# A change to a kernel

A Trainium2 kernel in raw Bass. Each change is traced through the code before it is run; then its result is given, and at the end why.

## The inputs

From the reference program:

~~~python
D_MODEL = 1024
BATCH = 1
SEQ = 512
DEPTH = 2
GRID_W = 64
CTX_LEN = 256
N_EVEN = (DEPTH + 1) // 2
N_ODD = DEPTH // 2
EPS = 1e-6
ROPE_BASE = 10000.0
RET_HEADS = 4
RET_DK = 128
RET_DV = 128
RET_CHUNK = 128
RET_QK = RET_HEADS * RET_DK
RET_VW = RET_HEADS * RET_DV
LRU_WIDTH = 512
LRU_BLOCKS = 8
LRU_BLOCK = LRU_WIDTH // LRU_BLOCKS
LRU_CONV = 4
LRU_C = 8.0
AB_SPLITS = (RET_QK, 2 * RET_QK, 2 * RET_QK + RET_VW, 2 * RET_QK + 2 * RET_VW,
             2 * RET_QK + 2 * RET_VW + LRU_WIDTH)
AB_IN = 2 * RET_QK + 2 * RET_VW + 2 * LRU_WIDTH
AB_MIX = RET_VW + LRU_WIDTH
MLA_HEADS = 16
MLA_NOPE = 64
MLA_ROPE = 32
MLA_V = 64
MLA_Q_RANK = 384
MLA_KV_RANK = 256
MLA_IN = MLA_Q_RANK + MLA_KV_RANK + MLA_ROPE
MLA_Q_BLOCK = 128
MLA_SCALE = (MLA_NOPE + MLA_ROPE) ** -0.5
MOE_GROUPS = 4
MOE_PER_GROUP = 8
MOE_EXPERTS = MOE_GROUPS * MOE_PER_GROUP
MOE_TOPK = 2
MOE_HIDDEN = 512
MOE_BLOCK = 128
kernel_name = 'hybrid_retention_rglru_mla_hmoe_dit'
~~~

The reference program's inputs, by name, type and shape:

~~~text
x: float32 [1, 512, 1024]
c: float32 [1, 1024]
ctx: float32 [1, 256, 1024]
c_ctx: float32 [1024]
ada_w: float32 [2, 1024, 6144]
ada_b: float32 [2, 6144]
norm_g: float32 [2, 2, 1024]
ab_w_in: float32 [1, 1024, 3072]
ab_w_out: float32 [1, 1024, 1024]
ret_decay_logit: float32 [1, 2, 4]
lru_conv_w: float32 [1, 4, 512]
lru_conv_b: float32 [1, 512]
lru_gate_w: float32 [1, 2, 2, 8, 64, 64]
lru_gate_b: float32 [1, 2, 2, 512]
lru_lambda: float32 [1, 2, 512]
mla_w_in: float32 [1, 1024, 672]
mla_q_norm_g: float32 [1, 384]
mla_kv_norm_g: float32 [1, 256]
mla_w_uq: float32 [1, 384, 1536]
mla_w_ukv: float32 [1, 256, 2048]
mla_w_out: float32 [1, 1024, 1024]
moe_group_w: float32 [2, 1024, 4]
moe_group_b: float32 [2, 4]
moe_expert_w: float32 [2, 1024, 32]
moe_expert_b: float32 [2, 32]
moe_w_gate: float32 [2, 32, 1024, 512]
moe_w_up: float32 [2, 32, 1024, 512]
moe_w_down: float32 [2, 32, 512, 1024]
final_norm_g: float32 [1024]
~~~

## The kernel

This version passes the check below. Parts that the changes do not touch are left out, as marked.

~~~python
import math
from contextlib import ExitStack
import numpy as np
import concourse.bass as bass
from concourse import mybir
F32 = mybir.dt.float32
I32 = mybir.dt.int32
ALU = mybir.AluOpType
ACT = mybir.ActivationFunctionType
AX = mybir.AxisListType.X
P = 128
DM = 1024
# ... lines 13 to 15 left out
DEPTH = 2
KD = DM // P
# ... lines 18 to 29 left out
AH, NOPE, ROPE, VD = 16, 64, 32, 64
QR, KVR = 384, 256
MLA_SCALE = (NOPE + ROPE) ** -0.5
G, EPG = 4, 8
E = G * EPG
HID = 512
HT_N = HID // P
CAP = P
ROUTES = G + E
# ... lines 39 to 41 left out
    def __init__(self, eng, sem, base=0):
        self.eng, self.sem, self.n = eng, sem, base
# ... lines 44 to 53 left out
class Scope:
# ... lines 55 to 67 left out
    def sb(self, name, shape, dt=F32, side=None):
        return self.stack.enter_context(self.nc.sbuf_tensor(f"{self.tag}_{name}", shape, dt, side=side))
    def ps(self, name, shape, dt=F32):
        return self.stack.enter_context(self.nc.psum_tensor(f"{self.tag}_{name}", shape, dt))
    def sem(self, name):
        self.sems.append(self.nc.alloc_semaphore(f"{self.tag}_{name}"))
        return self.sems[-1]
# ... lines 75 to 77 left out
    V = nc.vector
# ... lines 79 to 84 left out
def constants(nc, c, pool, zeroed, made):
    nc.gpsimd.memset(c.ident[:], 0.0).then_inc(zeroed, 1)
# ... lines 87 to 106 left out
        self.nc, self.c, self.a, self.t0, self.x_ready, self.T = nc, c, a, t0, x_ready, NT - t0
        T = self.T
# ... lines 109 to 130 left out
class NormRoute(RowNorm):
# ... lines 132 to 137 left out
        S = len(self.streams)
# ... lines 139 to 145 left out
        self.cols = sb("ncols", [P, S, KD])
        self.part = sb("npart", [P, S, ROUTES])
        self.bias = sb("nbias", [P, S, ROUTES])
        self.m_ready, self.m_done, self.scaled, self.h_done, self.tr_done, self.ev_act, self.ev_dve = (
            s.sem(n) for n in ("norm_m_ready", "norm_m_done", "norm_scaled", "norm_h_done", "norm_tr_done", "norm_ev_act", "norm_ev_dve"))
# ... lines 151 to 156 left out
    def load(self, sp):
        a, layer = self.a, self.layer
        sp.dma_start(self.g[:], a["norm_g"][layer, self.sub:self.sub + 1, :]
                     .to_broadcast([P, DM])).then_inc(self.g_ready, 16)
        for st in self.streams:
            sp.dma_start(self.mb[:, st].rearrange("p r n -> p (r n)"),
                         self.c.mods[st, layer:layer + 1, self.sub * 3 * DM:(self.sub * 3 + 2) * DM]
                         .to_broadcast([P, 2 * DM])).then_inc(self.m_ready, 16)
        for st in self.streams:
            sp.dma_start(self.cols[:, st], self.c.mods[st, layer, self.sub * 3 * DM:(self.sub * 3 + 1) * DM]
                         .rearrange("(p k) -> p k", k=KD)).then_inc(self.cols_ready, 16)
        for part, name in ((slice(0, G), "moe_group"), (slice(G, ROUTES), "moe_expert")):
# ... lines 169 to 171 left out
            sp.dma_start(self.rb[:, part], a[name + "_b"][layer:layer + 1, :].to_broadcast([P, n])).then_inc(self.rw_ready, 16)
    def prepare(self, dve, link, eps=True):
        V = self.nc.vector
        S = len(self.streams)
# ... lines 176 to 179 left out
        for st in self.streams:
# ... lines 181 to 183 left out
        for st in self.streams:
# ... lines 185 to 193 left out
    def take_bias(self, dve):
        S = len(self.streams)
        dve.wait_ge(self.bias_sum, 1)
        dve.wait_ge(self.rw_ready, 64)
        self.nc.vector.tensor_tensor(self.bias[:], self.bps.rearrange("p (s n) -> p s n", s=S),
                                     self.rb[:, None, :].to_broadcast([P, S, ROUTES]), ALU.add).then_inc(self.bias_done, 1)
    def scale(self, dve, t, half):
        cols = slice(half * 512, (half + 1) * 512)
# ... lines 202 to 205 left out
        self.nc.vector.tensor_tensor(self.h[:, t % self.HB, cols], self.c.X[:, self.t0 + t, cols],
                                     self.mb[:, self.stream(t), 1, cols], ALU.mult).then_inc(self.scaled, 1)
    def shift(self, dve, t, cols=slice(0, DM)):
# ... lines 209 to 216 left out
    def transpose(self, pe, t, half):
        pe.wait_ge(self.scaled, 2 * t + half + 1)
        if t >= 1:
            pe.wait_ge(self.ev_dve if half else self.ev_act, t)
        for j in range(4):
            k = 4 * half + j
            last = self.nc.tensor.transpose(self.tp[half][:, j, :], self.h[:, t % self.HB, k * P:(k + 1) * P],
                                            self.c.ident[:])
        last.then_inc(self.tr_done, 1)
    def first_half(self, act, t):
# ... lines 227 to 229 left out
        self.nc.scalar.copy(self.hT[:, 0:4, self.columns(t)], self.tp[0][:]).then_inc(self.ev_act, 1)
# ... lines 231 to 235 left out
    def logits(self, pe, t):
# ... lines 237 to 240 left out
        pe.wait_ge(self.ev_act, t + 1)
# ... lines 242 to 253 left out
    T = norm.T
# ... lines 255 to 273 left out
    T = norm.T
# ... lines 275 to 299 left out
def ab_project(nc, c, a, k, hT, rows, u, yT, space, gw, rest):
    with Scope(nc, "abp") as s:
        S = 2
# ... lines 303 to 308 left out
        NL = NB + 2 * LT
        laid = s.sb("laid", [NL, P])
# ... lines 311 to 317 left out
        R, I = ([RI[:, (2 * n + i) * TOK:(2 * n + i + 1) * TOK] for i in range(2)] for n in range(2))
# ... lines 319 to 333 left out
        ORDER = (2, 1, 4, 5, 3)
# ... lines 335 to 407 left out
        def load_bias(eng, r, buf, ready):
            l, cols = ada_columns(r)
            for st in range(2):
                eng.dma_start(bias_rows(buf, st), a["ada_b"][l, cols].rearrange("(j n) -> j n", n=512)).then_inc(ready, 16)
        @block.sync
        def _(sp):
# ... lines 414 to 417 left out
            def ada_chunk(r, kk, buf, ready):
                l, cols = ada_columns(r)
                sp.dma_start(buf, a["ada_w"][l, :, cols].rearrange("(p k) n -> p k n", k=KD)[:, kk, :]).then_inc(ready, 16)
# ... lines 421 to 426 left out
            def clear_slots(b):
                lo = 0 if b >= E else P // 8
                sp.dma_start(c.ys[b * P + lo:(b + 1) * P, :].rearrange("p (a n) -> p a n", a=4),
                             zero[lo:, None, :].to_broadcast([P - lo, 4, DM // 4])).then_inc(z_stored, 16)
# ... lines 431 to 451 left out
            for i in range(len(groups)):
# ... lines 453 to 474 left out
                if i in OUT_AT:
                    n = OUT_AT[i]
                    l, cols = ada_columns(ORDER[n])
# ... lines 478 to 486 left out
        def _(pool):
# ... lines 488 to 500 left out
            pool.wait_ge(ev_act, C)
# ... lines 502 to 511 left out
            for n, (b, lo) in enumerate((b, lo) for b in range(2) for lo in (0, L2)):
                pool.wait_ge(ev_act, C + (b + 1) * NT)
# ... lines 514 to 524 left out
        def _(pe):
# ... lines 526 to 541 left out
            def x_transposes(t):
                pe.wait_ge(scaled, t + 1)
                for half in range(2):
# ... lines 545 to 550 left out
                    last.then_inc(tr, 1)
# ... lines 552 to 554 left out
            nc.tensor.transpose(laid_cols, laid[:], c.ident[0:NL, 0:NL]).then_inc(laid_tr, 1)
# ... lines 556 to 567 left out
            for i, (b, what) in enumerate(groups):
# ... lines 569 to 571 left out
                if i >= RB:
                    pe.wait_ge(ev_act, i - RB + 1)
# ... lines 574 to 609 left out
        def _(act):
            act.dma_start(craw[:, 0, :], a["c"][0].rearrange("(p k) -> p k", k=KD)).then_inc(c_ready, 16)
            act.dma_start(craw[:, 1, :], a["c_ctx"].rearrange("(p k) -> p k", k=KD)).then_inc(c_ready, 16)
            act.dma_start(laid[0:NG, :], a["norm_g"][0, 0].rearrange("(k p) -> k p", p=P)).then_inc(p_ready, 16)
            act.dma_start(laid[NG:NW, :], a["lru_conv_w"][0].rearrange("t (c p) -> (t c) p", p=P)).then_inc(p_ready, 16)
            act.dma_start(laid[NW:NC, :], a["lru_conv_b"][0].rearrange("(c p) -> c p", p=P)).then_inc(p_ready, 16)
            act.dma_start(laid[NC:NB, :], a["lru_gate_b"][0].rearrange("d g (c p) -> (d g c) p", p=P)).then_inc(p_ready, 16)
            act.dma_start(laid[NB:NL, :], a["lru_lambda"][0].rearrange("d (c p) -> (d c) p", p=P)).then_inc(p_ready, 16)
# ... lines 618 to 630 left out
            for t in range(NT):
                act.wait_ge(tr, 2 * t + 1)
# ... lines 633 to 642 left out
            for i in range(C):
# ... lines 644 to 648 left out
                channels_out(nc.scalar.copy, i).then_inc(ev_act, 1)
            act.wait_ge(cols_set, 3)
            act.wait_ge(n4_done, 1)
            def row_groups(lo, hi):
                for i in range(C + lo, C + hi):
                    b, t = groups[i]
                    act.wait_ge(mm, i + 1)
                    if b == 1:
                        nc.scalar.mul(rows[:, b, t, :], ps[i % RB][:], RD ** -0.5).then_inc(ev_act, 1)
                    else:
                        nc.scalar.copy(rows[:, b, t, :], ps[i % RB][:]).then_inc(ev_act, 1)
# ... lines 660 to 680 left out
        def _(dve):
# ... lines 682 to 716 left out
            for n, lo in enumerate((0, NT // 2)):
                cols = slice(lo, lo + NT // 2)
                dve.wait_ge(root_done, n + 1)
                refined_rsqrt(nc, link, rstd[:, cols], root[:, cols], ms[:, cols], tmp[:, cols])
                for t in range(lo, lo + NT // 2):
                    if t >= 2:
                        dve.wait_ge(tr, 2 * (t - 2) + 2)
                    V.tensor_scalar(xn[t % 2], c.X[:, t, :], rstd[:, t:t + 1], None, ALU.mult).then_inc(scaled, 1)
                    if t >= 1:
                        dve.wait_ge(tr, 2 * (t - 1) + 2)
                        V.tensor_copy(hT[:, 4:8, (t - 1) * P:t * P],
                                      xps[2 * ((t - 1) % 2) + 1].rearrange("p (n m) -> p n m", m=P)).then_inc(tr_dve, 1)
            dve.wait_ge(tr, 2 * NT)
# ... lines 730 to 735 left out
            cols = mod_cols.rearrange("p n (j r) -> p r j n", r=32)
            V.tensor_copy(shift[:].rearrange("p s (j n) -> p s j n", j=2), cols[:, 0:2, 0:2, :]).then_inc(mod_ready, 1)
# ... lines 738 to 754 left out
            for ct in range(LT):
                dve.wait_ge(ev_act, 2 * ct + 2)
# ... lines 757 to 803 left out
def small_tables(nc, a, k, s, lam, take, dm):
# ... lines 805 to 809 left out
    ready, io, e_in, e_out, chain, lg_ready, xi_done, dm_done, dcols = (
        s.sem(n) for n in ("ready", "io", "e_in", "e_out", "tchain", "lg_ready", "xi_done", "dm_done", "dcols"))
    masked, tables_done = s.sem("masked"), s.sem("tables_done")
    def sync(sp):
        sp.dma_start(z[:, 0:2 * RH], a["ret_decay_logit"].rearrange("o d h -> o (d h)")
                     .to_broadcast([P, 2 * RH])).then_inc(ready, 16)
# ... lines 816 to 832 left out
        link = Chain(dve, chain)
        V = nc.vector
# ... lines 835 to 853 left out
        link(V.scalar_tensor_tensor(out=k.sp[:], in0=acc[:], scalar=2.0, in1=z[:], op0=ALU.mult, op1=ALU.add))
# ... lines 855 to 875 left out
def retention(nc, c, a, k, rows, qT, kT, w, w_ready, ms):
    ORDER = (list(range(NT)), list(range(CT))[::-1] + list(range(CT, NT))[::-1])
    with Scope(nc, "ret") as s:
        vz = [s.sb(f"vz{d}", [P, RH, RD]) for d in range(2)]
        st = s.sb("st", [P, 2, NT, RH, RD])
# ... lines 881 to 886 left out
        (trq, trk, evq, evk, vz_done, u_done, st_done, sc, sc_ev, o_done, o_ev, qx_done,
         chain, squared, tail) = (s.sem(n) for n in (
# ... lines 889 to 897 left out
        def _(pool):
            for n in range(NT - 1):
                for d in range(2):
# ... lines 901 to 903 left out
                    nc.gpsimd.tensor_tensor(vz[d][:], v_t[:, t].rearrange("p (h e) -> p h e", h=RH),
                                            k.zeta[:, d, :, None].to_broadcast([P, RH, RD]), ALU.mult).then_inc(vz_done, 1)
# ... lines 906 to 909 left out
        def _(pe):
            def transposes(t):
                for x, ps, ev, tr in ((q_t, tq, evq, trq), (k_t, tk, evk, trk)):
# ... lines 913 to 916 left out
                    last.then_inc(tr, 1)
# ... lines 918 to 965 left out
        def _(dve):
            link = Chain(dve, chain)
            V = nc.vector
            def sum_squares(t):
                dve.wait_ge(squared, t + 1)
                V.tensor_reduce(ms[:, t * RH:(t + 1) * RH], rows[:, 1, t].rearrange("p (h e) -> p h e", e=RD),
                                AX, ALU.add).then_inc(tail, 1)
# ... lines 973 to 995 left out
def ab_output(nc, c, a, room, rows, yT, w, w_ready, ms, ew):
    with Scope(nc, "abo") as s:
# ... lines 998 to 1001 left out
        spare = carve(c.lg[:].rearrange("p t n -> p (t n)"))
# ... lines 1003 to 1005 left out
        chain, root_done, r_done, tr, tr_ev, mm, x_done, gate_ready = (
            s.sem(n) for n in ("chain", "root_done", "r_done", "tr", "tr_ev", "mm", "x_done", "gate_ready"))
        logits = tp[0][:].rearrange("p h n -> p (h n)")[:, 0:NT * ROUTES].rearrange("p (t n) -> p t n", t=NT)
        side = tp[1][:].rearrange("p h n -> p (h n)")
        place = carve(room)
# ... lines 1011 to 1022 left out
        norm = NormRoute(nc, c, a, s, 0, 1, 0, lambda eng, n: eng.wait_ge(x_done, n + 1), c.h_rows,
# ... lines 1024 to 1038 left out
        def _(act):
            act.wait_ge(norm.eps_set, 1)
            nc.scalar.activation(root[:], ms[:], ACT.Sqrt, scale=1.0 / RD, bias=norm.eps[:]).then_inc(root_done, 1)
            for t in range(NT):
                act.wait_ge(tr, t + 1)
# ... lines 1044 to 1046 left out
        def _(dve):
# ... lines 1048 to 1059 left out
            dve.wait_ge(gate_ready, 32)
            mixer_out(norm, dve, link, lambda t, half: add_gated(nc, dve, link, c, gate, t, half, 0, ps, tmp, mm, x_done))
        @block.tensor
        def _(pe):
            def recurrent(n):
                t, half = divmod(n, 2)
                if n >= 4:
                    pe.wait_ge(x_done, n - 3)
# ... lines 1068 to 1089 left out
            for t in range(NT):
# ... lines 1091 to 1095 left out
                last.then_inc(tr, 1)
# ... lines 1097 to 1110 left out
def add_gated(nc, dve, link, c, gate, t, half, t0, ps, tmp, mm, x_done):
    st = 1 if t0 + t < CT else 0
    n = 2 * t + half
    cols = slice(half * 512, (half + 1) * 512)
    dve.wait_ge(mm, n + 1)
    link(nc.vector.tensor_tensor(tmp[n % 2][:], ps[n % len(ps)][:], gate[:, st, cols], ALU.mult))
    nc.vector.tensor_tensor(c.X[:, t0 + t, cols], c.X[:, t0 + t, cols], tmp[n % 2][:], ALU.add).then_inc(x_done, 1)
    dve.wait_ge(x_done, n + 1)
def load_gates(sp, c, gate, ready, layer, sub, streams):
    for st in range(streams):
        sp.dma_start(gate[:, st], c.mods[st, layer:layer + 1, (sub * 3 + 2) * DM:(sub * 3 + 3) * DM]
                     .to_broadcast([P, DM])).then_inc(ready, 16)
PIECE = KD * HID
# ... lines 1124 to 1145 left out
def mla_inputs(nc, c, a, hT, k):
# ... lines 1147 to 1150 left out
    with Scope(nc, "mlain") as s:
# ... lines 1152 to 1166 left out
        g_ready, mm, sq, root_done, chain, pchain, rows_done, tr, tr_ev, set_, rot, kr_done, cq_out = (s.sem(n) for n in (
            "g_ready", "mm", "sq", "root_done", "chain", "pchain", "rows_done", "tr", "tr_ev", "set", "rot", "kr_done", "cq_out"))
        evs = [s.sem("ev_act"), s.sem("ev_dve")]
# ... lines 1170 to 1225 left out
        def _(pe):
# ... lines 1227 to 1255 left out
            def turned(n, columns):
# ... lines 1257 to 1261 left out
                last.then_inc(tr, 1)
# ... lines 1263 to 1299 left out
        def _(dve):
# ... lines 1301 to 1307 left out
            def inverse(n, lo, hi, width):
                cols = slice(lo, hi)
# ... lines 1310 to 1332 left out
            for t in range(NT):
                dve.wait_ge(tr, t + 1)
# ... lines 1335 to 1343 left out
            for t in range(L):
                dve.wait_ge(tr, NT + t + 1)
                V.tensor_tensor(k.cqT[:, :, t * P:(t + 1) * P], tp[(NT + t) % 2][:, 0:QR // P, :],
                                g[:, 0:QR // P, None].to_broadcast([P, QR // P, P]), ALU.mult).then_inc(tr_ev, 1)
            for i in range(V_END + 1, len(groups), 2):
                evict(i)
def attention(nc, c, a, k):
# ... lines 1351 to 1358 left out
    with Scope(nc, "att") as s:
# ... lines 1360 to 1368 left out
        sc_done, mx, ex, inv_done, scaled, tr, ev_a, ev_d, pv_done, o_done = (
            s.sem(n) for n in ("sc_done", "mx", "ex", "inv_done", "scaled", "tr", "ev_a", "ev_d", "pv_done", "o_done"))
        block = s.block()
        def place(n):
            h, t = UNITS[n]
            return pT[n // 4 % 2][:, h % 2, :, (t % 2) * P:(t % 2 + 1) * P]
        @block.sync
        def _(sp):
# ... lines 1377 to 1379 left out
            sp.wait_ge(k.gate_ready, 32)
        @block.tensor
        def _(pe):
            def scores(n):
                h, t = UNITS[n]
                if n >= 2:
                    pe.wait_ge(ex, n - 1)
# ... lines 1387 to 1406 left out
            for n in range(N):
# ... lines 1408 to 1410 left out
                for b, ev in ((0, ev_a), (1, ev_d)):
                    if n >= 1:
                        pe.wait_ge(ev, n)
                    for i in range(3):
                        kt = 3 * b + i
                        last = nc.tensor.transpose(tp[b][:, i, :], pr[n % R][:, kt * P:(kt + 1) * P], c.ident[:])
                    last.then_inc(tr, 1)
# ... lines 1418 to 1422 left out
        def _(act):
            def evict(n):
                if n >= 8 and n % 4 == 0:
                    act.wait_ge(pv_done, n // 4 - 1)
                act.wait_ge(tr, 2 * n + 1)
                nc.scalar.copy(place(n)[:, 0:3, :], tp[0][:]).then_inc(ev_a, 1)
# ... lines 1429 to 1432 left out
            for n in range(N):
                act.wait_ge(mx, n + 1)
                if n >= R:
                    act.wait_ge(tr, 2 * (n - R) + 2)
                nc.scalar.activation(pr[n % R].rearrange("p (b m) -> p b m", b=2), sc[n % 2][:, :, 0:HALF], ACT.Exp, bias=nmax[:, n % R:n % R + 1],
                                     accum_out=tot[:, n % R:n % R + 1]).then_inc(ex, 1)
# ... lines 1439 to 1446 left out
        def _(dve):
            V = nc.vector
            def maximum(n):
                dve.wait_ge(sc_done, n + 1)
                if n >= R:
                    dve.wait_ge(ex, n - R + 1)
                V.tensor_reduce(nmax[:, n % R:n % R + 1], sc[n % 2][:, :, 0:HALF], mybir.AxisListType.XY,
                                ALU.max, negate=True).then_inc(mx, 1)
            def scale(n):
                i = slice(n % R, n % R + 1)
                dve.wait_ge(ex, n + 1)
                V.reciprocal(inv[:, i], tot[:, i]).then_inc(inv_done, 1)
                dve.wait_ge(inv_done, n + 1)
                V.tensor_scalar(pr[n % R], pr[n % R], inv[:, i], None, ALU.mult).then_inc(scaled, 1)
            def evict(n):
                if n >= 8 and n % 4 == 0:
                    dve.wait_ge(pv_done, n // 4 - 1)
                dve.wait_ge(tr, 2 * n + 2)
                V.tensor_copy(place(n)[:, 3:6, :], tp[1][:]).then_inc(ev_d, 1)
# ... lines 1466 to 1473 left out
def mla_output(nc, c, a, k, ew):
    L = NT - CT
    with Scope(nc, "mlao") as s:
# ... lines 1477 to 1480 left out
        mm, x_done, chain = (s.sem(n) for n in ("mm", "x_done", "chain"))
        logits = s.ps("logits", [P, L, ROUTES])[:]
        side = s.ps("side", [P, ROUTES])[:]
        spare = carve(k.QT[:, AH // 2:].rearrange("p h n -> p (h n)"))
# ... lines 1485 to 1487 left out
        homes = {"nmb": spare, "nh": spare, "ng": turned, "njunk": turned}
        def home(name, shape):
            if name == "nmb":
                return spare(name, [P, math.prod(shape[1:])]).rearrange("p (s r n) -> p s r n", s=1, r=2)
# ... lines 1492 to 1494 left out
        norm = NormRoute(nc, c, a, s, 1, 1, CT, lambda eng, n: eng.wait_ge(x_done, n + 1), c.h_rows, ew.h_stored,
                         home, logits, side, hT, L)
# ... lines 1497 to 1504 left out
        def _(pe):
# ... lines 1506 to 1514 left out
            for n in range(2 * L):
                t, half = divmod(n, 2)
                if n >= 4:
                    pe.wait_ge(x_done, n - 3)
# ... lines 1519 to 1532 left out
        def _(dve):
            link = Chain(dve, chain)
            norm.prepare(dve, link)
            mixer_out(norm, dve, link, lambda t, half: add_gated(nc, dve, link, c, k.gate, t, half, CT, ps, tmp, mm, x_done))
def mla_buffers(c, s, land, w_in):
    k = Box()
    k.held = Scope(s.nc, "mlakv").__enter__()
    k.KT = k.held.sb("KT", [P, AH, TOK], side="right")
    k.w_in, k.w_in_ready = w_in, c.w_in_ready
    k.pieces = [land[:, i * PIECE:(i + 1) * PIECE] for i in range(6)]
    k.room = land[:, 6 * PIECE:]
    low = carve(land[:, 0:2 * PIECE])
    k.V = low("V", [P, NT, AH * VD])
    k.ckT = low("ckT", [P, KVR // P, TOK])
    k.kr = low("kr", [P, NT, ROPE])
    k.joining = land[:, 2 * PIECE:6 * PIECE]
    k.QT = land[:, 2 * PIECE:4 * PIECE].rearrange("p (h n) -> p h n", h=AH)
    k.wo = land[:, 4 * PIECE:6 * PIECE].rearrange("p (k n) -> p k n", k=KD)
    high = carve(land[:, 4 * PIECE:])
    k.wq = high("wq", [P, QR // P, AH * (NOPE + ROPE)])
    k.wkv = high("wkv", [P, KVR // P, AH * (NOPE + VD)])
    k.cqT = high("cqT", [P, QR // P, SEQ])
    k.gate = high("gate", [P, 1 * DM]).rearrange("p (o n) -> p o n", o=1)
    k.kv = k.cqT.rearrange("p c n -> p (c n)").rearrange("p (t n) -> p t n", t=NT)
    k.rstd = s.sb("rstd", [P, NT])
# ... lines 1558 to 1563 stand in the diff
        k.gate_ready, k.heads_ready, k.wo_ready = (s.sem(n) for n in ("gate_ready", "heads_ready", "wo_ready"))
        k.q = c.hT[:].rearrange("p k n -> p (k n)").rearrange("p (t n) -> p t n", t=L)
        mla_inputs(nc, c, a, c.hT, k)
        attention(nc, c, a, k)
        k.held.__exit__(None, None, None)
        ew = ExpertWeights(nc, a, 1, [("g", 0), ("u", 0), ("d", 0)], [("g", 1, k.pieces[0]), ("u", 1, k.pieces[1])],
                           [("d", 1, k.pieces[2]), ("g", 2, k.pieces[4]), ("u", 2, k.pieces[5])], ("d", 2, k.pieces[3]), k.room)
# ... lines 1571 to 1583 left out
        def index(out, pattern, base, mult=0):
# ... lines 1585 to 1592 left out
def routing(nc, c, layer, t0, r, s, take, take_low, banks, idx0):
    T = NT - t0
# ... lines 1595 to 1602 left out
    both = take("both", [P, T, E])
# ... lines 1604 to 1617 left out
    pps, cps = (b[:, 0:T * E].rearrange("p (t e) -> p t e", t=T) for b in banks[0:2])
    lps = banks[2][:, 0:NB]
    first_ps = banks[4][:, 0:1]
    m_done, pos_done, chain, first_hot_done, first_sum, first_listed, hots_done, list_done, counted, listed = (
        s.sem(n) for n in ("m_done", "pos_done", "rchain", "first_hot_done", "first_sum", "first_listed", "hots_done",
                           "list_done", "counted", "listed"))
    def tensor(pe):
        def turn_over(n):
            for _ in range(n):
                nc.tensor.matmul(banks[3], c.ident[:], c.X[:, NT - 1, 0:banks[3].shape[1]], start=True, stop=True)
        turn_over(4)
        pe.wait_ge(m_done, 1)
        nc.tensor.matmul(pps, c.before[:], both, start=True, stop=(T == 1))
        for j in range(1, T):
            nc.tensor.matmul(pps[:, j:, :], c.ones[:], both[:, 0:T - j, :], start=False, stop=(j == T - 1))
        nc.tensor.matmul(cps, c.ones[:], both, start=True, stop=True).then_inc(pos_done, 1)
# ... lines 1634 to 1644 left out
    def vector(dve, products_read):
        link = Chain(dve, chain)
        V = nc.vector
# ... lines 1648 to 1650 left out
        def first_hot(out, vals, top, order, tmp, best, n):
            link(V.tensor_reduce(top[:, :, 0], vals, AX, ALU.max))
            link(V.tensor_tensor(tmp, vals, top.to_broadcast([P, T, n]), ALU.is_equal))
            link(V.tensor_tensor(tmp, tmp, order[:, None, :].to_broadcast([P, T, n]), ALU.mult))
            link(V.tensor_reduce(best[:, :, 0], tmp, AX, ALU.max))
            link(V.tensor_tensor(out, tmp, best.to_broadcast([P, T, n]), ALU.is_equal))
        gtop, best, e1, e2, wt = t1
        first_hot(g4[0], gl, gtop, iog, g4[1], best, G)
        best_group = g4[0][:, :, :, None].to_broadcast([P, T, G, EPG])
        link(V.tensor_tensor(sel, el.rearrange("p t (g e) -> p t g e", g=G), best_group, ALU.mult))
        link(V.tensor_reduce(e8[0], sel.rearrange("p t g e -> p t e g"), AX, ALU.add))
        first_hot(e8[1], e8[0], e1, ioe, e8[2], best, EPG)
        link(V.scalar_tensor_tensor(out=e8[3], in0=e8[1], scalar=-1e30, in1=e8[0], op0=ALU.mult, op1=ALU.add))
        first_hot(e8[4], e8[3], e2, ioe, e8[2], best, EPG)
        for k, hot8 in ((0, e8[1]), (1, e8[4])):
            link(V.tensor_tensor(pick[:, k, :].rearrange("p (t g e) -> p t g e", t=T, g=G), best_group,
                                 hot8[:, :, None, :].to_broadcast([P, T, G, EPG]), ALU.mult))
        V.tensor_tensor(both.rearrange("p t e -> p (t e)"), pick[:, 0, :], pick[:, 1, :], ALU.add).then_inc(m_done, 1)
        link(V.tensor_tensor(r.gshift[:, 0:T, :], gl, gtop.to_broadcast([P, T, G]), ALU.subtract))
        link(V.tensor_tensor(r.eshift[:, 0:T], e2[:, :, 0], e1[:, :, 0], ALU.subtract))
        def of_choice(values, into):
            link(V.tensor_tensor(chosen, pick, values, ALU.mult))
            link(V.tensor_reduce(into, chosen.rearrange("p k (t e) -> p (k t) e", e=E), AX, ALU.add))
        def of_expert(values, into):
            link(V.tensor_tensor(chosen.rearrange("p k (t e) -> p (k t) e", e=E), pick.rearrange("p k (t e) -> p (k t) e", e=E),
                                 values[:, None, :].to_broadcast([P, 2 * T, E]), ALU.mult))
            link(V.tensor_reduce(into, chosen.rearrange("p k (t e) -> p (k t) e", e=E), AX, ALU.add))
        of_expert(ioE, expert)
        link(V.tensor_tensor(first_tok, both[:, :, 0], tokid, ALU.mult))
        dve.wait_ge(pos_done, 1)
        V.tensor_tensor(row_hot[:, 0:T, :], iop[:, None, :].to_broadcast([P, T, P]),
                        pps[:, :, 0:1].to_broadcast([P, T, P]), ALU.is_equal).then_inc(first_hot_done, 1)
        link(V.tensor_reduce(cnt, cps.rearrange("p t e -> p e t"), AX, ALU.add))
# ... lines 1684 to 1686 left out
        of_choice(pps.rearrange("p t e -> p (t e)")[:, None, :].to_broadcast([P, 2, T * E]), pos)
# ... lines 1688 to 1694 left out
        link(V.scalar_tensor_tensor(out=starts, in0=starts, scalar=float(E - 1), in1=ioE,
                                    op0=ALU.add, op1=ALU.subtract))
        of_expert(starts, start)
        link(V.scalar_tensor_tensor(out=blk, in0=nb, scalar=0.0, in1=start, op0=ALU.is_gt, op1=ALU.mult))
        link(V.tensor_tensor(blk, blk, expert, ALU.add))
        link(V.tensor_tensor(blk, blk, nb, ALU.add))
        link(V.scalar_tensor_tensor(out=row, in0=nb, scalar=-float(CAP), in1=pos, op0=ALU.mult, op1=ALU.add))
        for k in range(2):
            half = slice(k * T, (k + 1) * T)
            link(V.tensor_tensor(blk_hot[:, half, :], iob[:, None, :].to_broadcast([P, T, NB]),
# ... lines 1705 to 1707 left out
            V.tensor_tensor(row_hot[:, half, :], iop[:, None, :].to_broadcast([P, T, P]),
                            row[:, half, None].to_broadcast([P, T, P]), ALU.is_equal).then_inc(hots_done, 1)
        link(V.scalar_tensor_tensor(out=r.slot[:, 0:2 * T], in0=blk, scalar=float(CAP), in1=row,
                                    op0=ALU.mult, op1=ALU.add))
# ... lines 1712 to 1760 left out
def further_blocks(nc, c, a, layer, t0, r, s, buf, before, gate):
    T = NT - t0
    OVB = T * 2 - 1
    wg, wu, wd, idx, spare, xg, xT, sg, h, hT, y, xps, gps, ups, hps, yps = buf
    w_ready, idx_done, x_ready, xtr, xt, gu, sg_done, h_done, htr, ht, down, y_done, stored = (
        s.sem(n) for n in ("m_w_ready", "m_idx_done", "m_x_ready", "m_xtr", "m_xt", "m_gu", "m_sg_done", "m_h_done",
                           "m_htr", "m_ht", "m_down", "m_y_done", "m_stored"))
# ... lines 1768 to 1856 left out
def experts(nc, c, a, layer, t0, r, w, gate=None, following=None):
    with Scope(nc, f"exp{layer}") as s:
        S = len(w.g)
        LOOPS = (E - 1) // S
        H, Q = P // 2, P // 4
        HC = HID // 2
# ... lines 1863 to 1865 left out
        spare = s.sb("spare", [1, 1])
# ... lines 1867 to 2146 left out
        def _(dve):
# ... lines 2148 to 2172 left out
            def rows_out(n, q, i, rows):
                def work(rows):
# ... lines 2175 to 2177 left out
                    if gate is not None:
                        if rows == Q:
                            for j in range(4):
                                part, cols = slice(j * Q, (j + 1) * Q), slice(j * HC, (j + 1) * HC)
                                done = nc.vector.tensor_tensor(y[q][0:Q, cols], yps[j // 2][part, 0:HC], gate[part, cols], ALU.mult)
# ... lines 2183 to 2214 left out
def combine(nc, c, a, layer, t0, r):
    T = NT - t0
    SUMMED = (1, 3)
    ADDED = [t for t in range(T) if t not in SUMMED]
    with Scope(nc, f"comb{layer}") as s:
# ... lines 2220 to 2223 left out
        weighed, added, summed, diag_done, chain = (s.sem(n) for n in ("weighed", "added", "summed", "diag_done", "chain"))
        gs, ex = s.sb("gs", [P, T]), s.sb("ex", [P, T])
        exp_done, w_done = s.sem("exp_done"), s.sem("w_done")
# ... lines 2227 to 2247 left out
        def _(act):
            nc.scalar.activation(r.gshift[:, 0:T, :], r.gshift[:, 0:T, :], ACT.Exp).then_inc(exp_done, 1)
            nc.scalar.activation(ex[:], r.eshift[:, 0:T], ACT.Exp).then_inc(exp_done, 1)
            act.wait_ge(w_done, 1)
            for t, k in diag:
                nc.scalar.mul(diag[t, k][:], c.ident[:], r.w[:, k, t:t + 1]).then_inc(diag_done, 1)
            def weigh(t):
                act.wait_ge(got[t][0], 16)
                nc.scalar.mul(y[t][0][:], y[t][0][:], r.w[:, 0, t:t + 1]).then_inc(weighed, 1)
# ... lines 2257 to 2263 left out
        def _(dve):
            link = Chain(dve, chain)
            V = nc.vector
            V.memset(norm.eps[:], EPS).then_inc(norm.eps_set, 1)
            dve.wait_ge(exp_done, 2)
            link(V.tensor_reduce(gs[:], r.gshift[:, 0:T, :], AX, ALU.add))
            link(V.scalar_tensor_tensor(out=gs[:], in0=ex[:], scalar=1.0, in1=gs[:], op0=ALU.add, op1=ALU.mult))
            link(V.reciprocal(r.w[:, 0, 0:T], gs[:]))
            V.tensor_tensor(r.w[:, 1, 0:T], r.w[:, 0, 0:T], ex[:], ALU.mult).then_inc(w_done, 1)
            dve.wait_ge(w_done, 1)
            def add(t):
                y0, y1 = y[t]
                dve.wait_ge(got[t][1], 16)
                dve.wait_ge(weighed, ADDED.index(t) + 1)
# ... lines 2278 to 2287 left out
        def _(pe):
            for t in SUMMED:
                for half in range(2):
                    cols = slice(half * 512, (half + 1) * 512)
                    nc.tensor.matmul(xs[t][:, cols], c.ident[:], c.X[:, t0 + t, cols], start=True, stop=False)
            for n, t in enumerate(SUMMED):
                for k in range(2):
                    pe.wait_ge(diag_done, 2 * n + k + 1)
                    pe.wait_ge(got[t][k], 16)
                    for half in range(2):
                        cols = slice(half * 512, (half + 1) * 512)
                        last = nc.tensor.matmul(xs[t][:, cols], diag[t, k][:], y[t][k][:, cols], start=False, stop=(k == 1))
                last.then_inc(summed, 1)
def combine_into_mla(nc, c, a, r, m):
    T = NT
    layer = 0
    IN = KVR + ROPE
    with Scope(nc, f"comb{layer}") as s:
        place = carve(m.joining)
        y = [[place(f"y{b}{k}", [P, DM]) for k in range(2)] for b in range(T)]
# ... lines 2308 to 2318 stand in the diff
        cps = side[:, 0:5 * KD]
# ... lines 2320 to 2328 stand in the diff
        block = s.block()
        def stream(t):
# ... lines 2331 to 2340 stand in the diff
            link = Chain(pool, pchain)
            def refine(t):
                col = slice(t, t + 1)
                rstd, ms, tmp = norm.rstd[:, col], norm.ms[:, col], norm.tmp[:, col]
                pool.wait_ge(inverted, t + 1)
                link(nc.gpsimd.tensor_scalar(ms, ms, 1.0 / DM, EPS, ALU.mult, ALU.add))
                link(nc.gpsimd.tensor_tensor(tmp, rstd, rstd, ALU.mult))
# ... lines 2348 to 2358 left out
        def _(act):
            nc.scalar.activation(r.gshift[:, 0:T, :], r.gshift[:, 0:T, :], ACT.Exp).then_inc(exp_done, 1)
            nc.scalar.activation(ex[:], r.eshift[:, 0:T], ACT.Exp).then_inc(exp_done, 1)
            act.wait_ge(w_done, 1)
            def weigh(t):
                act.wait_ge(got[t], 32)
                nc.scalar.mul(y[t][0][:], y[t][0][:], r.w[:, 0, t:t + 1]).then_inc(weighed, 1)
            def evict(t):
                act.wait_ge(tr, 2 * t + 1)
                for kk in range(4):
                    last = nc.scalar.mul(c.hT[:, kk, t * P:(t + 1) * P], tp[2 * (t % 2)][:, kk, :],
                                         cols[:, 2 * stream(t) + 1, kk:kk + 1])
                last.then_inc(ev_act, 1)
            weigh(0)
            weigh(1)
            act.wait_ge(cols_done, 2)
# ... lines 2375 to 2380 left out
        def _(dve):
            link = Chain(dve, chain)
            V = nc.vector
            V.memset(norm.eps[:], EPS).then_inc(norm.eps_set, 1)
            def inverse(t):
                col = slice(t, t + 1)
                dve.wait_ge(norm.root_done, t + 1)
                V.reciprocal(norm.rstd[:, col], norm.root[:, col]).then_inc(inverted, 1)
            def evict(t):
                dve.wait_ge(tr, 2 * t + 2)
# ... lines 2391 to 2400 stand in the diff
                dve.wait_ge(refined, t + 1)
                st = stream(t)
                V.scalar_tensor_tensor(out=m.kv[:, t, :], in0=kps[t % KB][:, 0:KVR], scalar=m.rstd[:, t:t + 1],
# ... lines 2404 to 2425 stand in the diff
                link(V.scalar_tensor_tensor(out=y0[:], in0=y1[:], scalar=r.w[:, 1, t:t + 1], in1=y0[:],
                                            op0=ALU.mult, op1=ALU.add))
                link(V.tensor_tensor(y0[:], y0[:], gate[:, stream(t), :], ALU.mult))
                V.tensor_tensor(c.X[:, t, :], c.X[:, t, :], y0[:], ALU.add).then_inc(x_done, 1)
                if t >= 1:
# ... lines 2431 to 2441 stand in the diff
            inverse(T - 1)
            latents(T - 3)
            latents(T - 2)
# ... lines 2445 to 2463 stand in the diff
                for half in range(2):
                    if t >= 2:
                        pe.wait_ge(ev_dve if half else ev_act, t - 1)
                    for j in range(4):
                        kk = 4 * half + j
                        last = nc.tensor.transpose(tp[2 * (t % 2) + half][:, j, :], c.X[:, t, kk * P:(kk + 1) * P], c.ident[:])
                    last.then_inc(tr, 1)
            def latents(t):
# ... lines 2472 to 2487 stand in the diff
                    latents(t - 1)
            latents(T - 1)
def routed(s):
    r = Box()
    r.slot = s.sb("slot", [P, 2 * NT], I32)
    r.tok = s.sb("tok", [P, E + 2 * NT], I32)
    r.more = s.sb("more", [P, 2 * NT], I32)
    r.cnt = s.sb("cnt", [P, E], I32)
    r.gshift = s.sb("gshift", [P, NT, G])
# ... lines 2497 to 2505 left out
class FinalNorm(RowNorm):
# ... lines 2507 to 2510 left out
    def load(self, sp):
        sp.dma_start(self.g[:], self.a["final_norm_g"].rearrange("(o n) -> o n", o=1)
                     .to_broadcast([P, DM])).then_inc(self.g_ready, 16)
# ... lines 2514 to 2523 left out
def backbone(nc, a, out):
    c = Box()
    c.out = out
    c.mods = nc.dram_tensor("mods", (2, DEPTH, 6 * DM), F32, kind="Internal").ap()
    c.h_rows = nc.dram_tensor("h_rows", (TOK, DM), F32, kind="Internal").ap()
    slots = (E + 2 * NT - 1) * P
    c.ys = nc.dram_tensor("ys", (slots, DM), F32, kind="Internal").ap()
    with Scope(nc, "all") as s:
        c.X = s.sb("X", [P, NT, DM])
        c.hT = s.sb("hT", [P, KD, TOK])
        c.lg = s.sb("lg", [P, NT, ROUTES])
        c.ident, c.ones, c.before = (s.sb(n, [P, P]) for n in ("ident", "ones", "before"))
# ... lines 2536 to 2542 stand in the diff
            with Scope(nc, "tables") as s1:
                k = Box()
                k.sp = s1.sb("sp", [P, 2 * RH + 2 * LT])
                k.lg = s1.sb("lg", [P, 2 * RH])
                k.zeta, k.dec = s1.sb("zeta", [P, 2, RH]), s1.sb("dec", [P, 2, RH])
                k.tables = 3 * RH * P
                tables = carve(room[:, 0:k.tables])
                k.XI = tables("XI", [P, 2, RH, P])
# ... lines 2551 to 2556 stand in the diff
                combine_into_mla(nc, c, a, r, k)
                ew = mla_layer(nc, c, a, k)
            moe_rows(nc, c, a, 1, CT, r, ew, c.X[:, 0, :])
        combine(nc, c, a, 1, CT, r)
_INS = ['x', 'c', 'ctx', 'c_ctx', 'ada_w', 'ada_b', 'norm_g', 'ab_w_in', 'ab_w_out', 'ret_decay_logit',
        'lru_conv_w', 'lru_conv_b', 'lru_gate_w', 'lru_gate_b', 'lru_lambda', 'mla_w_in', 'mla_q_norm_g',
        'mla_kv_norm_g', 'mla_w_uq', 'mla_w_ukv', 'mla_w_out', 'moe_group_w', 'moe_group_b', 'moe_expert_w',
        'moe_expert_b', 'moe_w_gate', 'moe_w_up', 'moe_w_down', 'final_norm_g']
def rope_tables():
# ... lines 2566 to 2573 left out
    def laid(ang):
        both = np.stack([np.cos(ang), np.sin(ang)]).astype(np.float32)
        return np.ascontiguousarray(both.reshape(2, SEQ // P, P, -1).transpose(2, 0, 1, 3))
    return {"ret_cs": laid(ang1), "mla_cs": laid(ang2)}
# ... lines 2578 to 2592 left out
~~~

## The check

Each version is built for the chip and then run in the instruction-level simulator with its race detector on. The run must end, and the outputs must be finite and agree with the reference within bounds. A version can fail by a data race, a semaphore race, a deadlock, NaN or inf, wrong values, a read of memory that it has not written, or a refusal by the build. The simulator fills memory that was never written with NaN and refuses most reads of bytes that still belong to an earlier tile. The race detector takes semaphore waits and drains, with what follows from them, as order. Queue order serves between TensorE's matmuls and transposes, except in the row-tile case below; on another engine it does not order a compute instruction's write after an earlier compute instruction's read, whatever the distance. It also counts as data races, when nothing orders them, two engines on one PSUM bank and 32-partition quadrant, reads included; two matmuls from different row tiles of one tiling mode into one bank and quadrant; and two Pool instructions in which different Q7 cores both read or both write the same 16 partitions, the cores being counted from each operand's start partition. A wait on an engine's compute instruction covers its earlier compute instructions. Most reads of SBUF or PSUM bytes last written under another tensor's name are refused, padding included.

## Change 1, to the kernel above

~~~diff
--- before.py
+++ after.py
@@ -1558,6 +1558,10 @@
     return k
 def load_w_in(sp, c, a, w_in):
     sp.dma_start(w_in, a["mla_w_in"][0].rearrange("(k p) n -> p k n", p=P)).then_inc(c.w_in_ready, 16)
+    for st in range(2):
+        sp.dma_start(c.laid[2 * st * KD:(2 * st + 2) * KD, :],
+                     c.mods[st, 1, 0:2 * DM].rearrange("(k p) -> k p", p=P)).then_inc(c.laid_ready, 16)
+    sp.dma_start(c.laid[4 * KD:5 * KD, :], a["norm_g"][1, 0].rearrange("(k p) -> k p", p=P)).then_inc(c.laid_ready, 16)
 def mla_layer(nc, c, a, k):
     L = NT - CT
     with Scope(nc, "mlak") as s:
@@ -2308,11 +2312,12 @@
         got = [s.sem(f"got{b}") for b in range(T)]
         gate = place("gate", [P, 2, DM])
         gs, ex = s.sb("gs", [P, T]), s.sb("ex", [P, T])
-        laid = place("laid", [P, P])[0:5 * KD, :]
+        laid = c.laid[0:5 * KD, :]
         cols = s.sb("cols", [P, 5, KD])
         spare = carve(m.KT[:].rearrange("p h n -> p (h n)"))
         m.qbias = c.X[:, 0, 0:QR]
-        wide = spare("wide", [P, 2, KD, P])
+        both, wide = spare("both", [P, KD, P]), spare("wide", [P, KD, P])
+        mixed = spare("mixed", [P, IN])
         bias = spare("bias", [P, 2, IN])
         tp = [s.ps(f"tp{i}", [P, 4, P]) for i in range(4)]
         side = s.ps("side", [P, 512])
@@ -2320,9 +2325,9 @@
         KB = 3
         kbank = [s.ps(f"kps{i}", [P, QR]) for i in range(KB)]
         kps = [bank[:, 0:IN] for bank in kbank]
-        (gate_ready, weighed, x_done, chain, exp_done, w_done, laid_ready, cols_tr, cols_done, wide_done, tr, ev_act,
+        (gate_ready, weighed, x_done, chain, exp_done, w_done, cols_tr, cols_done, wide_done, tr, ev_act,
          ev_dve, pchain, inverted, refined, kv_done, kv_out, spread, taken) = (s.sem(n) for n in (
-             "gate_ready", "weighed", "x_done", "chain", "exp_done", "w_done", "laid_ready", "cols_tr", "cols_done",
+             "gate_ready", "weighed", "x_done", "chain", "exp_done", "w_done", "cols_tr", "cols_done",
              "wide_done", "tr", "ev_act", "ev_dve", "pchain", "inverted", "refined", "kv_done", "kv_out", "spread", "taken"))
         norm = RowNorm(nc, c, a, s, 0, lambda eng, t: eng.wait_ge(x_done, t + 1),
                        lambda name, shape: spare(name, shape), carve(c.lg[:].rearrange("p t n -> p (t n)")))
@@ -2331,10 +2336,6 @@
             return 1 if t < CT else 0
         @block.sync
         def _(sp):
-            for st in range(2):
-                sp.dma_start(laid[2 * st * KD:(2 * st + 2) * KD, :],
-                             c.mods[st, 1, 0:2 * DM].rearrange("(k p) -> k p", p=P)).then_inc(laid_ready, 16)
-            sp.dma_start(laid[4 * KD:, :], a["norm_g"][1, 0].rearrange("(k p) -> k p", p=P)).then_inc(laid_ready, 16)
             load_gates(sp, c, gate, gate_ready, layer, 1, 2)
         @block.gpsimd
         def _(pool):
@@ -2391,10 +2392,10 @@
                 V.tensor_tensor(c.hT[:, 4:KD, t * P:(t + 1) * P], tp[2 * (t % 2) + 1][:],
                                 cols[:, 2 * stream(t) + 1, 4:KD, None].to_broadcast([P, 4, P]), ALU.mult).then_inc(ev_dve, 1)
             def take_bias(st):
-                dve.wait_ge(spread, 2 - st)
+                dve.wait_ge(spread, 4 - st)
                 V.tensor_copy(bias[:, st, :], (kps[KB - 1], side[:, 0:IN])[st]).then_inc(taken, 1)
             def take_query_bias():
-                dve.wait_ge(spread, 3)
+                dve.wait_ge(spread, 2)
                 V.tensor_copy(m.qbias, kbank[1][:]).then_inc(taken, 1)
             def latents(t):
                 dve.wait_ge(kv_done, t + 1)
@@ -2404,22 +2405,25 @@
                                        in1=bias[:, st, 0:KVR], op0=ALU.mult, op1=ALU.add)
                 V.scalar_tensor_tensor(out=m.kr[:, t, :], in0=kps[t % KB][:, KVR:], scalar=m.rstd[:, t:t + 1],
                                        in1=bias[:, st, KVR:], op0=ALU.mult, op1=ALU.add).then_inc(kv_out, 1)
-            dve.wait_ge(exp_done, 2)
-            link(V.tensor_reduce(gs[:], r.gshift[:, 0:T, :], AX, ALU.add))
-            link(V.scalar_tensor_tensor(out=gs[:], in0=ex[:], scalar=1.0, in1=gs[:], op0=ALU.add, op1=ALU.mult))
-            link(V.reciprocal(r.w[:, 0, 0:T], gs[:]))
-            V.tensor_tensor(r.w[:, 1, 0:T], r.w[:, 0, 0:T], ex[:], ALU.mult).then_inc(w_done, 1)
             dve.wait_ge(cols_tr, 1)
             link(V.tensor_copy(cols[:].rearrange("p a k -> p (a k)"), cps))
             for st in range(2):
                 V.scalar_tensor_tensor(out=cols[:, 2 * st + 1, :], in0=cols[:, 2 * st + 1, :], scalar=1.0, in1=cols[:, 4, :],
                                        op0=ALU.add, op1=ALU.mult).then_inc(cols_done, 1)
             for st in (1, 0):
-                V.tensor_copy(wide[:, st], cols[:, 2 * st, :, None].to_broadcast([P, KD, P])).then_inc(wide_done, 1)
+                V.tensor_copy(both[:, :, (1 - st) * P // 2:(2 - st) * P // 2],
+                              cols[:, 2 * st, :, None].to_broadcast([P, KD, P // 2])).then_inc(wide_done, 1)
+            V.tensor_copy(wide, cols[:, 0, :, None].to_broadcast([P, KD, P])).then_inc(wide_done, 1)
+            dve.wait_ge(exp_done, 2)
+            link(V.tensor_reduce(gs[:], r.gshift[:, 0:T, :], AX, ALU.add))
+            link(V.scalar_tensor_tensor(out=gs[:], in0=ex[:], scalar=1.0, in1=gs[:], op0=ALU.add, op1=ALU.mult))
+            link(V.reciprocal(r.w[:, 0, 0:T], gs[:]))
+            V.tensor_tensor(r.w[:, 1, 0:T], r.w[:, 0, 0:T], ex[:], ALU.mult).then_inc(w_done, 1)
+            dve.wait_ge(spread, 1)
+            V.tensor_copy(mixed, side[:, 0:IN]).then_inc(taken, 1)
             dve.wait_ge(w_done, 1)
             dve.wait_ge(cols_done, 2)
             dve.wait_ge(gate_ready, 32)
-            take_bias(1)
             for t in range(T):
                 y0, y1 = y[t]
                 dve.wait_ge(weighed, t + 1)
@@ -2431,11 +2435,12 @@
                     evict(t - 1)
                     inverse(t - 1)
                 if t == 0:
+                    take_query_bias()
+                if t == 1:
+                    take_bias(1)
                     take_bias(0)
-                if t == 1:
-                    take_query_bias()
                 if t == 3:
-                    dve.wait_ge(taken, 3)
+                    dve.wait_ge(taken, 4)
                 if t >= 3:
                     latents(t - 3)
             evict(T - 1)
@@ -2445,19 +2450,22 @@
             latents(T - 1)
         @block.tensor
         def _(pe):
-            pe.wait_ge(laid_ready, 48)
-            nc.tensor.transpose(cps, laid[:], c.ident[0:5 * KD, 0:5 * KD]).then_inc(cols_tr, 1)
-            def spread_shift(n, st):
-                pe.wait_ge(wide_done, n + 1)
-                if n == 0:
-                    pe.wait_ge(m.w_in_ready, 16)
+            pe.wait_ge(c.laid_ready, 48)
+            nc.tensor.transpose(cps, laid, c.ident[0:5 * KD, 0:5 * KD]).then_inc(cols_tr, 1)
+            def spread_shift():
+                pe.wait_ge(wide_done, 2)
+                pe.wait_ge(m.w_in_ready, 16)
                 for j in range(KD):
-                    last = nc.tensor.matmul((kps[KB - 1], side[:, 0:IN])[st], wide[:, st, j, :], m.w_in[:, j, QR:],
-                                            start=(j == 0), stop=(j == KD - 1))
+                    last = nc.tensor.matmul(side[:, 0:IN], both[:, j, :], m.w_in[:, j, QR:], start=(j == 0), stop=(j == KD - 1))
                 last.then_inc(spread, 1)
+            def spread_stream(st):
+                pe.wait_ge(taken, 1)
+                one = c.ident[:, (1 - st) * P // 2:(1 - st) * P // 2 + 1].to_broadcast([P, P])
+                nc.tensor.matmul((kps[KB - 1], side[:, 0:IN])[st], one, mixed, start=True, stop=True).then_inc(spread, 1)
             def spread_query_shift():
+                pe.wait_ge(wide_done, 3)
                 for j in range(KD):
-                    last = nc.tensor.matmul(kbank[1][:], wide[:, 0, j, :], m.w_in[:, j, 0:QR], start=(j == 0), stop=(j == KD - 1))
+                    last = nc.tensor.matmul(kbank[1][:], wide[:, j, :], m.w_in[:, j, 0:QR], start=(j == 0), stop=(j == KD - 1))
                 last.then_inc(spread, 1)
             def turned(t):
                 pe.wait_ge(x_done, t + 1)
@@ -2472,16 +2480,17 @@
                 if t >= KB:
                     pe.wait_ge(kv_out, t - KB + 1)
                 if t == 1:
-                    pe.wait_ge(taken, 3)
+                    pe.wait_ge(taken, 4)
                 pe.wait_ge(ev_act, t + 1)
                 pe.wait_ge(ev_dve, t + 1)
                 for j in range(KD):
                     last = nc.tensor.matmul(kps[t % KB], c.hT[:, j, t * P:(t + 1) * P], m.w_in[:, j, QR:],
                                             start=(j == 0), stop=(j == KD - 1))
                 last.then_inc(kv_done, 1)
-            spread_shift(0, 1)
-            spread_shift(1, 0)
+            spread_shift()
             spread_query_shift()
+            spread_stream(1)
+            spread_stream(0)
             for t in range(T):
                 turned(t)
                 if t >= 1:
@@ -2536,7 +2545,7 @@
         c.x_ready = s.sem("x_ready")
         r = routed(s)
         c.io, c.gshift = r.io, r.gshift
-        c.w_in_ready = s.sem("w_in_ready")
+        c.w_in_ready, c.laid_ready = s.sem("w_in_ready"), s.sem("laid_ready")
         with Scope(nc, "home") as s0:
             land = s0.sb("pieces", [P, 6 * PIECE + SLOTS * DM])[:]
             home, room = land[:, 0:6 * PIECE], land[:, 6 * PIECE:]
@@ -2551,6 +2560,7 @@
                 k.DT = tables("DT", [P, RH, P])
                 ew = ab_layer(nc, c, a, k, home, room)
             w_in = land[:, 0:KD * (QR + KVR + ROPE)].rearrange("p (k n) -> p k n", k=KD)
+            c.laid = land[:, 2 * PIECE - P:2 * PIECE]
             moe_rows(nc, c, a, 0, 0, r, ew, following=lambda sp: load_w_in(sp, c, a, w_in))
             with Scope(nc, "mla") as s1:
                 k = mla_buffers(c, s1, land, w_in)
~~~

### Trace

1. The hunks, in order.
- `load_w_in`: gains three DMAs into `c.laid` rows 0:16, 16:32, 32:40, each adding 16 to `c.laid_ready`.
- `laid` becomes `c.laid[0:40, :]`; the `place("laid")` carve goes. `wide` shrinks to [P,8,128]; `both` [P,8,128] and `mixed` [P,288] are carved from `m.KT`.
- The local semaphore `laid_ready` is dropped.
- The sync block loses the three DMAs and keeps `load_gates`.
- `take_bias` waits `spread >= 4 - st`; `take_query_bias` waits `spread >= 2`.
- VectorE: the `cols` work moves ahead of the `gs`/`r.w` work; two copies into `both`, one into `wide` (`wide_done` 1..3); a new copy `side[:, 0:IN]` to `mixed` increments `taken`.
- The loop: query bias at t=0, both stream biases at t=1, `taken >= 4` at t=3.
- TensorE: `spread_shift` writes `side` from `both`; `spread_stream` uses a broadcast column of `ident`; the query spread waits `wide_done >= 3`.
- `latents(1)` on TensorE waits `taken >= 4`; the order is shift, query, stream 1, stream 0.
- `c.laid_ready` is allocated in scope "all".
- `c.laid = land[:, 2*PIECE-P : 2*PIECE]`.

2. Where `c.laid` sits. `PIECE = KD * HID` = 4096, so `c.laid` is columns 8064:8192 of `land`. `w_in` takes columns 0 : 8·672 = 5376, with no overlap. `low = carve(land[:, 0:2*PIECE])` holds V, ckT and kr. The printed shapes suggest NT=6 and TOK=768 (SEQ 512 plus CTX_LEN 256): V 6·1024 = 6144, ckT 2·768 = 1536, kr 6·32 = 192, total 7872. A carve that runs upward from 0 ends below 8064; the body of `carve` is left out. In either direction, a clash needs a writer of V, ckT or kr before the transpose at the head of `combine_into_mla`. `latents` writes `m.kr` only after `kv_done`, which follows that transpose on TensorE. `joining` begins at column 8192. The tensor name is the same `pieces` for the DMA writer and the transposing reader.

3. Do the new DMAs overwrite live expert weights? Columns 8064:8192 are the tail of the second piece; the old `w_in` load covers all of piece 0 and columns 4096:5376 of piece 1. So both pieces it already touched include the one `c.laid` uses. The point at which `following` is called inside `experts` and the waits before it are left out. If those waits cover the whole of piece 1, they cover the tail. The layer-0 assignment of pieces is also left out. Nothing printed shows a later reader of that tail. The source `c.mods[st, 1, 0:2*DM]` is stored in `ab_project` (the `OUT_AT` stores), several scopes earlier, and `NormRoute.load` reads `c.mods` in `ab_output`, ahead of the experts. Only the three DMAs increment `laid_ready`, and the wait asks for all 48, so no partial count can meet it.

4. The removed sync block. It contained three DMAs and no waits. `gate` is carved before the dropped `laid`, so `y` and `gate` keep their offsets.

5. Space in `m.KT`: 16·768 = 12288 floats. The carve grows by 288 floats (1024+1024+288 against 2048). The RowNorm takings are left out; the growth is small. PSUM: four `tp`, `side`, three `kbank` give 8 banks, unchanged.

6. Values. `cols[:, 2*st]` is the shift of stream st. For st=1 the slice is `0*P//2 : 1*P//2` = 0:64; for st=0 it is 64:128. All 128 columns of `both` are written. As `lhsT`, column m of `both[:, j, :]` gives output partition m, so `side` rows 0..63 hold shift₁·W and rows 64..127 hold shift₀·W. `spread_stream(1)` takes `ident[:, 0:1]` broadcast, so out[m,n] = mixed[0,n], stream 1, into `side` (index 1). `spread_stream(0)` takes `ident[:, 64:65]`, row 64, stream 0, into `kps[2]`. `take_bias(st)` reads the same tuple by the same index. The query bias uses `cols[:, 0]`, as `wide[:, 0]` did. The arithmetic agrees with the earlier version.

7. Legality of `one`. It is an SBUF stationary operand, fp32, dim 0 stepping one row, the free dim of step 0 and count 128; K=128, M=128, N=288 ≤ 512. The Trainium skill, "SBUF — State Buffer", requires dim 0 to step one row and treats later dims as element steps; both hold. On a zero step in a stationary operand the Trainium skill does not say. This stays an open risk of a build refusal; no printed line shows a refusal.

8. Counts on `spread`: 1 shift, 2 query, 3 stream 1, 4 stream 0, one engine, and the Trainium skill, "PSUM — Partial Sum Buffer", states that matmuls complete in program order. `take_bias(1)` waits 3, `take_bias(0)` waits 4, the query waits 2, the `mixed` copy waits 1. On `taken`: 1 mixed, 2 query, 3 and 4 the biases, all from VectorE. Each number names the intended producer.

9. The `side` bank over time. The transpose writes `cps`; VectorE reads it after `cols_tr >= 1`. `spread_shift` overwrites after `wide_done >= 2`, a wait on later VectorE instructions, which covers the `cps` read. The `mixed` copy follows `spread >= 1`; meanwhile TensorE writes only `kbank[1]`. `spread_stream(1)` rewrites `side` after `taken >= 1`, which also orders its read of `mixed`. `take_bias(1)` reads after `spread >= 3`, while stream 0 writes `kbank[2]`, another bank. Every `first_mm` opens a group only after the previous group in that bank has ended and been read.

10. The `kbank` reuse. TensorE `latents(0)` writes `kps[0]`, untouched by spreads. `latents(1)` writes `kps[1]` after `taken >= 4`, covering the query read (2); `latents(2)` writes `kps[2]` behind the same wait, covering read 4. `latents(3)` waits `kv_out >= 1`; `latents(5)` waits 3.

11. Same-engine hazards on VectorE. The `cols` copy is linked. The two `scalar_tensor_tensor` write rows 1 and 3; the `both` and `wide` copies read rows 2 and 0. The two writes of `both` are disjoint. `evict` reads rows 1 and 3 after `cols_done >= 2`. `bias` is read in `latents(0)` at t=3 after `taken >= 4`. `m.qbias` overwrites `X[:, 0, 0:384]`: it now runs at t=0, directly after the add into `X[:, 0]` and before `evict(0)`.

12. That last move needs a close trace. Before, `take_query_bias` ran at t=1, after `evict(0)`, whose `dve.wait_ge(tr, 2)` covered TensorE's transposes of `X[:, 0]`; those follow `x_done >= 1`, so the add was ordered too. Now at t=0 the `if t >= 1` branch is skipped, and the only wait is `spread >= 2`, which precedes `turned(0)` on TensorE. `turned(0)` waits `x_done >= 1` and transposes `c.X[:, 0, kk*P:(kk+1)*P]` for kk=0..2, exactly columns 0:384. The copy increments `taken` to 2, and TensorE first waits for `taken >= 4` in `latents(1)`, after `turned(0)`. No wait lies between the copy's write and those reads in either direction. The copy is also unordered with the add just before it, which reads and writes the same bytes with no link, and with the RowNorm read of `X[:, 0]` behind `x_done`.

13. Deadlock check: `taken >= 4` needs VectorE t=1, which needs `tr >= 2` and `spread >= 4`; both come earlier on TensorE. No cycle forms.

14. Weighing. The unordered write of `m.qbias` over `X[:, 0, 0:384]` exists on every schedule, against VectorE's own add and TensorE's transposes. Corrupted tile-0 values would come later. The zero-step stationary operand is only a possible earlier refusal. The forecast is a data race at `take_query_bias`.

Verdict before the run: it fails with a data race (chance of passing: 4 in 100).

### Result

The version failed with a data race.

~~~text
RaceCondition: Single-core race (core 0)
WRITE(all_X) without proper synchronization with prior op READ(all_X) which is Activation instruction #374, but this WRITE is only synchronized with Activation instructions through #372.
Prior Instruction I-5616 : ACT Activation wait:S[comb0_x_done]>=1 out=[dt.float32@mlakv_KT_set+3936:[[12288, 128], [1, 1024]], dt.float32@all_lg_set:[[216, 128], [1, 1]]] in=[dt.float32@all_X_set:[[6144, 128], [1, 1024]], 0, 1, 0] func=ActivationFunctionType.Square  update:S[comb0_norm_sq_done]++1
Current Instruction I-5708 : DVE TensorCopy wait:S[comb0_spread]>=2 out=[dt.float32@all_X_set:[[6144, 128], [1, 384]]] in=[dt.float32@comb0_kps1_set:[[384, 128], [1, 384]]]  update:S[comb0_taken]++1
~~~

## Trying a fix

Step 12 found it. The current DVE TensorCopy waiting `comb0_spread` >= 2 is `take_query_bias` at t=0; the prior Activation #374, I-5616, is the tile-0 Square read of `all_X`. The copy is synchronized only through #372. It must again follow `evict(0)` and `inverse(0)`.

~~~diff
--- before.py
+++ after.py
@@ -2435,7 +2435,6 @@
                     evict(t - 1)
                     inverse(t - 1)
-                if t == 0:
+                if t == 1:
                     take_query_bias()
-                if t == 1:
                     take_bias(1)
                     take_bias(0)
~~~

At t=1, `evict(0)` waits `tr` >= 2 for both transposes of tile 0, and `inverse(0)` waits `root_done` >= 1, which likely covers the Square. `taken` still counts mixed, query, stream 1, stream 0, and `taken` >= 4 is reached at t=1, before TensorE needs it in `latents(1)`. No space or bank changes. The remaining risk is a hidden fault in the new `c.laid` or in the zero-step stationary operand. Chance of passing: 90 in 100.

The patched version passed the check.

The run confirms that the old place, behind `evict(0)` and `inverse(0)`, clears the reported pair and that no further fault shows; it was not run on a chip. It cures the fault: the overwrite of tile 0 is ordered again. It gives up one part of the change, the query bias at t=0, so `kbank[1]` is held until t=1. That the wait on `root_done` covers the Square rests on left-out lines, as the forecast's "likely" says.

## Why change 1 failed

The rule is the checker's: only semaphore waits and drains, with what follows from them, order a write after another engine's read. Before the change, `evict(0)` and `inverse(0)` supplied those waits; the second likely covered ScalarE's read.

A chip would be exposed too: the Trainium skill, "Trainium Architecture — The Big Picture", says engines synchronize only through semaphores, so the Square or the transposes could read bias values in place of X (not run).

The trace in hindsight. Step 12 decided it: it found the right write. It led with TensorE's transposes and the preceding add; the reported partner, ScalarE's Square, appears as "the RowNorm read", and the wait that likely covered it before, `root_done` in `inverse(0)`, went unnamed. The other two pairs were not reported; the patched version orders both through `tr >= 2`. Steps 2, 3 and 5 rested on left-out lines (`carve`, the waits before `following`, the RowNorm takings), and the patched version closes them for this check. It also settles step 7: the build accepts the zero-step stationary operand `one`; its behaviour on a chip is not run.

To carry over. When a write over bytes that are still in use, such as `m.qbias` over `c.X[:, 0]`, moves earlier, list every earlier read and write of those bytes on every engine. Then check that a wait or an explicit drain ahead of the new position, or what follows from one, orders the write after each of them. The waits that did so at the old position may stand inside neighbouring helpers; they need not be kept if others give the same order.
